# A change to a kernel

A Trainium2 kernel in Tile. Each change is traced through the code before it is run; then its result is given, and at the end why.

## The inputs

From the reference program:

~~~python
D_MODEL = 2048
BATCH = 1
SEQ = 256
DEPTH = 1
DEC_BATCH = 1
DEC_SEQ = 64
PAST_LEN = 512
CHUNK = 64
MIX_WIDTH = D_MODEL
CONV_CH = MIX_WIDTH // 2
CONV_GROUPS = 8
CONV_DW_WIDTH = 31
HEAD_DIM = 128
GDN_WIDTH = MIX_WIDTH - CONV_CH
GDN_HEADS = GDN_WIDTH // HEAD_DIM
SHORT_CONV = 4
FFN_DIM = 11 * D_MODEL // 4
FFN_CONV = 3
EPS = 1e-6
IN_COLS = 2 * CONV_CH + 4 * GDN_WIDTH + 2 * GDN_HEADS
kernel_name = "hymba_conformer_gdn_convffn_stream"
_drawn_inputs = setup_inputs
def setup_inputs(seed: int = 0) -> dict:
    key = jax.random.key(seed)
    ks = jax.random.split(key, 32)
    f32 = jnp.float32
    def nrm(k, shape, s):
        return jax.random.normal(k, shape, f32) * s
    L = DEPTH
    a_val = jax.random.uniform(ks[10], (L, GDN_HEADS), f32, 1.0, 16.0)
    dtv = jnp.exp(jax.random.uniform(ks[11], (L, GDN_HEADS), f32, math.log(1e-3), math.log(0.1)))
    dt_bias = dtv + jnp.log(-jnp.expm1(-dtv))
    return {
        "x_prompt": nrm(ks[0], (BATCH, SEQ, D_MODEL), 1.0),
        "x_sample": nrm(ks[1], (DEC_BATCH, DEC_SEQ, D_MODEL), 1.0),
        "state_conv": nrm(ks[2], (L, DEC_BATCH, CONV_DW_WIDTH - 1, CONV_CH), 0.5),
        "state_qkv_conv": nrm(ks[3], (L, DEC_BATCH, SHORT_CONV - 1, 3 * GDN_WIDTH), 1.0),
        "state_gdn": nrm(ks[4], (L, DEC_BATCH, GDN_HEADS, HEAD_DIM, HEAD_DIM), 0.1),
        "state_ffn_conv": nrm(ks[5], (L, DEC_BATCH, FFN_CONV - 1, 2 * FFN_DIM), 1.0),
        "g_pre_mix": 1.0 + nrm(ks[6], (L, D_MODEL), 0.05),
        "w_in": nrm(ks[7], (L, D_MODEL, IN_COLS), D_MODEL ** -0.5),
        "w_dw": nrm(ks[8], (L, CONV_DW_WIDTH, CONV_CH), CONV_DW_WIDTH ** -0.5),
        "b_dw": nrm(ks[9], (L, CONV_CH), 0.02),
        "gn_g": 1.0 + nrm(ks[12], (L, CONV_CH), 0.05),
        "gn_b": nrm(ks[13], (L, CONV_CH), 0.02),
        "w_sc": nrm(ks[14], (L, SHORT_CONV, 3 * GDN_WIDTH), SHORT_CONV ** -0.5),
        "a_log": jnp.log(a_val),
        "dt_bias": dt_bias,
        "onorm_g": 1.0 + nrm(ks[15], (L, HEAD_DIM), 0.05),
        "w_out": nrm(ks[16], (L, MIX_WIDTH, D_MODEL), MIX_WIDTH ** -0.5),
        "g_post_mix": 1.0 + nrm(ks[17], (L, D_MODEL), 0.05),
        "g_pre_ffn": 1.0 + nrm(ks[18], (L, D_MODEL), 0.05),
        "w_up": nrm(ks[19], (L, D_MODEL, 2 * FFN_DIM), D_MODEL ** -0.5),
        "w_ffn_dw": nrm(ks[20], (L, FFN_CONV, 2 * FFN_DIM), FFN_CONV ** -0.5),
        "b_ffn_dw": nrm(ks[21], (L, 2 * FFN_DIM), 0.02),
        "w_down": nrm(ks[22], (L, FFN_DIM, D_MODEL), FFN_DIM ** -0.5),
        "g_post_ffn": 1.0 + nrm(ks[23], (L, D_MODEL), 0.05),
    }
def setup_inputs(seed=0):
    import zlib
    import numpy as np
    out = dict(_drawn_inputs(seed))
    spreads = {}
    factors = {'gn_b': 4.5, 'b_ffn_dw': 3.484}
    for name, (base, spread) in spreads.items():
        noise = np.random.default_rng([zlib.crc32(name.encode()), seed]).standard_normal(out[name].shape)
        drawn = base * np.exp(spread * noise) if base else spread * noise
        out[name] = __import__('jax').numpy.asarray(drawn.astype(out[name].dtype))
    for name, factor in factors.items():
        out[name] = (out[name] * factor).astype(out[name].dtype)
    return out
~~~

## The kernel

This version passes the check below. Parts that the changes do not touch are left out, as marked.

~~~python
from contextlib import ExitStack
import numpy as np
import concourse.bass as bass
import concourse.tile as tile
from concourse import mybir
from concourse._compat import with_exitstack
F32 = mybir.dt.float32
F32R = mybir.dt.float32r
AF = mybir.ActivationFunctionType
ALU = mybir.AluOpType
AX = mybir.AxisListType
PSUM = bass.MemoryType.PSUM
DRAM = bass.MemoryType.DRAM
P = 128
D = 2048
KB = D // P
TP = 256
TS = 64
T = TP + TS
NH = 8
NFB = 44
NQ = 4
QB = NFB // NQ
EPS = 1e-6
HALF = 1024
PAR = {}
# ... lines 27 to 34 left out
NPAR = _o
NGV = 64
FPAR = {"w_f": (0, 88 * 3), "b_f": (88 * 3, 88), "s_ffn": (88 * 4, 88 * 2)}
NFP = 88 * 6
CST = {}
# ... lines 40 to 43 left out
NCST = _o
CHUNKS = ((0, 128), (128, 128), (259, 64))
def chunk_constants():
    i = np.arange(P)
    c = np.zeros((P, NCST), np.float32)
    def put(name, m):
        o, w = CST[name]
        c[:, o:o + w] = m
    put("ident", np.eye(P))
    put("tri", i[:, None] <= i[None, :])
    put("strict", i[:, None] > i[None, :])
    put("ones", 1.0)
    for name, b in (("m16", 16), ("m32", 32)):
        r, q = i[:, None] // b, i[None, :] // b
        put(name, (r % 2 == 0) & (q == r + 1))
    return c
@with_exitstack
def trunk_kernel(ctx, tc, ins, outs):
    nc = tc.nc
    V, S, G, PE = nc.vector, nc.scalar, nc.gpsimd, nc.tensor
    PRI_W = 600
    boost = [0]
    PRI_E = 3000
    const = ctx.enter_context(tc.tile_pool(name="const", bufs=1))
    wst = ctx.enter_context(tc.tile_pool(name="wst", bufs=3))
    wsp = ctx.enter_context(tc.tile_pool(name="wsp", bufs=3))
    act = ctx.enter_context(tc.tile_pool(name="act", bufs=1))
    small = ctx.enter_context(tc.tile_pool(name="small", bufs=2))
    ps_p = ctx.enter_context(tc.tile_pool(name="ps_p", bufs=2, space=PSUM))
    ps_t = ctx.enter_context(tc.tile_pool(name="ps_t", bufs=2, space=PSUM))
    ps_g = ctx.enter_context(tc.tile_pool(name="ps_g", bufs=4, space=PSUM))
    dram = ctx.enter_context(tc.tile_pool(name="dram", bufs=1, space=DRAM))
    par = const.tile([P, NPAR], F32, tag="par", name="par")
    cst = const.tile([P, NCST], F32, tag="cst", name="cst")
    gpar = const.tile([P, 16], F32, tag="gpar", name="gpar")
    def pv(name, a=None, b=None):
        o, w = PAR[name]
        if a is None:
            return par[:, o:o + w]
        return par[:, o + a:o + (a + 1 if b is None else b)]
    def cv(name, n=P, m=P):
        o, _ = CST[name]
        return cst[0:n, o:o + m]
    pre = []
    def load_dma(src):
        w = wst.tile([P, HALF], F32, tag="w", name="w")
        dst = w[:, 0:src.free_size()]
        if len(src.shape) == 3:
            dst = dst.rearrange("p (a f) -> p a f", a=src.shape[1])
        nc.sync.dma_start(dst, src)
        return w
    def load_split(src, width):
        with tc.high_priority(offset=boost[0]):
            w = pre.pop(0) if pre else load_dma(src)
            hi = wsp.tile([P, HALF], F32R, tag="whi", name="whi")
            lo = wsp.tile([P, HALF], F32R, tag="wlo", name="wlo")
            S.copy(hi[:, 0:width], w[:, 0:width])
            V.tensor_tensor(lo[:, 0:width], w[:, 0:width], hi[:, 0:width].bitcast(F32), ALU.subtract)
        return hi, lo
    def block_matmul(ps, src, rhs, nks):
        nk = sum(nks)
        k0 = 0
        for nk_part in nks:
            hi, lo = load_split(src[:, k0 * P:(k0 + nk_part) * P], nk_part * P)
            for j in range(nk_part):
                xh, xl = rhs(k0 + j)
                wh = hi[:, j * P:(j + 1) * P]
                PE.matmul(ps, wh, xh, start=(k0 + j == 0), stop=False)
                PE.matmul(ps, wh, xl, start=False, stop=False)
            for j in range(nk_part):
                xh, xl = rhs(k0 + j)
                PE.matmul(ps, lo[:, j * P:(j + 1) * P], xh, start=False, stop=(k0 + j == nk - 1))
            k0 += nk_part
    def split_act(hi, lo, x):
        S.copy(hi, x)
        V.tensor_tensor(lo, x, hi.bitcast(F32), ALU.subtract)
    nhalf = const.tile([P, 8], F32, tag="nhalf", name="nhalf")
    G.memset(nhalf, -0.5)
    warm = const.tile([P, 1], F32, tag="warm", name="warm")
    S.activation(warm, nhalf[:, 0:1], AF.Silu)
    rstat = const.tile([P, 4], F32, tag="rstat", name="rstat")
    G.memset(rstat, 1.0)
    def rstd_broadcast(accs):
        pst = ps_g.tile([P, 512], F32, tag="g", name="pst")
        for i, a in enumerate(accs):
            for c, (o, n) in enumerate(((0, 128), (128, 128), (256, 64))):
                PE.matmul(pst[0:n, c:c + 1], a[:, o:o + n], cv("ones", P, 1), start=(i == 0 and c == 0),
                          stop=(i == len(accs) - 1), skip_group_check=True)
        V.tensor_scalar(rstat[:, 0:2], pst[:, 0:2], 1.0 / D, EPS, ALU.mult, ALU.add)
        V.tensor_scalar(rstat[0:64, 2:3], pst[0:64, 2:3], 1.0 / D, EPS, ALU.mult, ALU.add)
        rr = small.tile([P, 3], F32, tag="rr", name="rr")
        G.tensor_tensor(rr, rstat[:, 0:3], nhalf[:, 0:3], ALU.pow)
        psb = ps_g.tile([P, 512], F32, tag="g", name="psb")
        for c, (o, n) in enumerate(((0, 128), (128, 128), (256, 64))):
            dg = small.tile([P, P], F32, tag="dg", name="dg")
            V.tensor_scalar(dg[0:n, 0:n], cv("ident", n, n), rr[0:n, c:c + 1], None, ALU.mult)
            PE.matmul(psb[:, o:o + n], cv("ones", n, P), dg[0:n, 0:n], start=True, stop=True)
        return psb[:, 0:T]
    hi_t = act.tile([P, KB, T], F32R, tag="hhi", name="hhi")
    lo_t = act.tile([P, KB, T], F32R, tag="hlo", name="hlo")
    rb = act.tile([P, T], F32, tag="rb", name="rb")
    b_hi, b_lo = [None] * KB, [None] * KB
    def split_mix(i, x):
        b_hi[i] = act.tile([P, T], F32R, tag=f"bh{i}", name=f"bh{i}")
        b_lo[i] = act.tile([P, T], F32R, tag=f"bl{i}", name=f"bl{i}")
        split_act(b_hi[i], b_lo[i], x)
    def hx(k):
        return hi_t[:, k, :], lo_t[:, k, :]
    pa = ctx.enter_context(ExitStack())
    with tc.tile_pool(name="xp", bufs=1) as xp:
        xt = [xp.tile([P, 4, T], F32, tag=f"x{i}", name=f"xt{i}") for i in range(4)]
        with tc.high_priority():
            nc.sync.dma_start(par[:, 0:NGV], ins["par"][:, 0:NGV])
            nc.sync.dma_start(xt[0][:, 0:2, :], ins["x"][:, 0:2, :])
            nc.sync.dma_start(xt[0][:, 2:4, :], ins["x"][:, 2:4, :])
            pre.append(load_dma(ins["w_in"][8][:, 0:HALF]))
            for i in range(1, 4):
                nc.sync.dma_start(xt[i], ins["x"][:, 4 * i:4 * i + 4, :])
            pre.append(load_dma(ins["w_in"][8][:, HALF:2 * HALF]))
            nc.sync.dma_start(cst, ins["cst"])
        nc.sync.dma_start(par[:, NGV:NPAR], ins["par"][:, NGV:NPAR])
        nc.sync.dma_start(gpar[:, 0:8], ins["a_log"].partition_broadcast(P))
        nc.sync.dma_start(gpar[:, 8:16], ins["dt_bias"].partition_broadcast(P))
        with tc.high_priority(offset=PRI_E):
            for k in range(KB):
                x = xt[k // 4][:, k % 4, :]
                g = pv("g1", k)
                S.activation(hi_t[:, k, :], x, AF.Identity, scale=g)
                V.scalar_tensor_tensor(lo_t[:, k, :], x, g, hi_t[:, k, :].bitcast(F32), ALU.mult, ALU.subtract)
                if k % 4 == 3:
                    i = k // 4
                    sq = xp.tile([P, 4, T], F32, tag=f"sq{i}", name=f"sq{i}")
                    if i % 2 == 0:
                        S.activation(sq, xt[i], AF.Square)
                    else:
                        G.tensor_tensor(sq, xt[i], xt[i], ALU.mult)
# ... lines 180 to 185 left out
        for b in (8, 0):
            ps = ps_p.tile([P, 512], F32, tag="p", name="ps_first")
            block_matmul(ps[:, 0:T], ins["w_in"][b], hx, (8, 8))
            first.append(ps)
        with tc.high_priority(offset=PRI_E):
            S.copy(rb, rstd_broadcast([sq0[:, 0, :], sq0[:, 1, :]]))
    boost[0] = PRI_W
    cb = pa.enter_context(tc.tile_pool(name="cb", bufs=2, reuse_waits="tile"))
    gd = pa.enter_context(tc.tile_pool(name="gd", bufs=2, reuse_waits="tile"))
    gate = {}
    def gates():
        wba_t = wst.tile([P, HALF], F32, tag="w", name="wba")
        wba = wba_t[:, 0:KB * 16].rearrange("p (k c) -> p k c", c=16)
        nc.sync.dma_start(wba, ins["w_ba"])
        psba = ps_p.tile([P, 512], F32, tag="p", name="psba")
        for hf in range(2):
            wz = wsp.tile([P, HALF], F32R, tag="whi", name="wz")
            wz3 = wz.rearrange("p (k c) -> p k c", c=P)
            G.memset(wz.bitcast(F32), 0.0)
            src = wba[:, hf * 8:(hf + 1) * 8, :]
            S.copy(wz3[:, :, 0:16], src)
            V.tensor_tensor(wz3[:, :, 16:32], src, wz3[:, :, 0:16].bitcast(F32), ALU.subtract)
            for j in range(8):
                k = hf * 8 + j
                PE.matmul(psba[:, 0:T], wz3[:, j, :], hi_t[:, k, :], start=(k == 0), stop=False)
                PE.matmul(psba[:, 0:T], wz3[:, j, :], lo_t[:, k, :], start=False, stop=(k == KB - 1))
        baT = cb.tile([32, T], F32, tag="sg", name="baT")
        V.tensor_tensor(baT, psba[0:32, 0:T], rb[0:32, :], ALU.mult)
        ba = const.tile([P, 3, 16], F32, tag="ba", name="ba")
        G.memset(ba, 0.0)
        pst = ps_t.tile([P, 512], F32, tag="t", name="pst_ba")
        for c, (o, n) in enumerate(((0, 128), (128, 128), (256, 64))):
            PE.transpose(pst[0:n, c * 32:(c + 1) * 32], baT[:, o:o + n], cv("ident", 32, 32))
            S.copy(ba[0:n, c, :], pst[0:n, c * 32:c * 32 + 16])
            V.tensor_tensor(ba[0:n, c, :], ba[0:n, c, :], pst[0:n, c * 32 + 16:c * 32 + 32], ALU.add)
        beta = const.tile([P, 3, NH], F32, tag="beta", name="beta")
        S.activation(beta, ba[:, :, 0:8], AF.Sigmoid)
        gt = const.tile([P, 3, NH], F32, tag="gt", name="gt")
        dtb = gpar[:, 8:16].unsqueeze(1).to_broadcast((P, 3, NH))
        ax = small.tile([P, 3, NH], F32, tag="ax", bufs=1, name="ax")
        V.tensor_tensor(ax, ba[:, :, 8:16], dtb, ALU.add)
        na = small.tile([P, 3, NH], F32, tag="na", bufs=1, name="na")
        V.scalar_tensor_tensor(na, ax, -1.0, ax, ALU.mult, ALU.min)
        ex = small.tile([P, 3, NH], F32, tag="ex", bufs=1, name="ex")
        S.activation(ex, na, AF.Exp)
        ea = small.tile([P, NH], F32, tag="ea", bufs=1, name="ea")
        S.activation(ea, gpar[:, 0:8], AF.Exp)
        sden = small.tile([P, 3, NH], F32, tag="sden", bufs=1, name="sden")
# ... lines 234 to 236 left out
        s2 = small.tile([P, 3, NH], F32, tag="s2", bufs=1, name="s2")
        V.tensor_tensor(s2, sden, sden, ALU.mult)
        pl = small.tile([P, 3, NH], F32, tag="pl", bufs=1, name="pl")
# ... lines 240 to 245 left out
        eG = const.tile([P, 3, NH], F32, tag="eG", name="eG")
        neG = const.tile([P, 3, NH], F32, tag="neG", name="neG")
        kdec = const.tile([P, 3, NH], F32, tag="kdec", name="kdec")
        eGl = const.tile([P, 3, NH], F32, tag="eGl", name="eGl")
        G.memset(eG, 1.0)
        G.memset(kdec, 1.0)
        E = [act.tile([P, T], F32, tag=f"bh{8 + h}", name=f"E{h}") for h in range(NH)]
        for c, (o, n) in enumerate(CHUNKS):
            psg = ps_g.tile([P, 512], F32, tag="g", name="psg")
# ... lines 255 to 263 left out
            for h0 in range(0, NH, w):
                rg = gd.tile([P, 512], F32, tag="np", name="rg")
                eg = gd.tile([P, 512], F32, tag="wtp", name="eg")
# ... lines 267 to 269 left out
                psd = ps_g.tile([P, 512], F32, tag="g", name="psd")
# ... lines 271 to 276 left out
    def emask(c, h):
        n = CHUNKS[c][1]
        return gate["E"][h][0:n, c * P:c * P + n]
    oT = [None] * NH
    nqkv = const.tile([P, 24, 2, 3], F32, tag="nqkv", name="nqkv")
    ubufs = [cb.tile([P, 380], F32, tag=f"ub{i}", bufs=1, name=f"ub{i}") for i in range(3)]
    for u in ubufs:
        G.memset(u[:, 0:30], 0.0)
    gvar = [const.tile([P, 3, 2], F32, tag=f"gvar{i}", name=f"gvar{i}") for i in range(2)]
    for t in gvar:
        G.memset(t, 1.0)
    def conv_block(b):
        if b == 0:
            psg_, psv = first
        else:
            psg_ = ps_p.tile([P, 512], F32, tag="p", name="psgate")
            block_matmul(psg_[:, 0:T], ins["w_in"][8 + b], hx, (8, 8))
        ub = ubufs[b % 3]
        with tc.high_priority(offset=PRI_E):
            sg = cb.tile([P, T], F32, tag="sg", name="sg")
# ... lines 297 to 299 left out
        if b:
            psv = ps_p.tile([P, 512], F32, tag="p", name="psv")
            block_matmul(psv[:, 0:T], ins["w_in"][b], hx, (8, 8))
        with tc.high_priority(offset=PRI_E):
# ... lines 304 to 308 left out
        cvt = cb.tile([P, 350], F32, tag="cvt", name="cvt")
# ... lines 310 to 312 left out
        pt = ps_t.tile([P, 512], F32, tag="t", name="pt_c")
        st = cb.tile([P, 3, 6], F32, tag="bst", name="bst")
# ... lines 315 to 320 left out
        rs = cb.tile([P, 3], F32, tag="grs", name="grs")
        G.tensor_scalar(rs, gv[:, :, 1], EPS, None, ALU.add)
        G.tensor_tensor(rs, rs, nhalf[:, 0:3], ALU.pow)
        nm = cb.tile([P, 3], F32, tag="gnm", name="gnm")
        V.scalar_tensor_tensor(nm, gv[:, :, 0], -1.0, rs, ALU.mult, ALU.mult)
        un = cb.tile([P, 3, P], F32, tag="un", bufs=1, name="un")
        pt2 = ps_t.tile([P, 512], F32, tag="t", name="pt_c2")
        for c, (o, n) in enumerate(ch):
            S.activation(un[0:n, c, :], pt[0:n, c * P:(c + 1) * P], AF.Identity, scale=rs[0:n, c:c + 1],
                         bias=nm[0:n, c:c + 1])
            PE.transpose(pt2[:, c * P:c * P + n], un[0:n, c, :], cv("ident", n, n))
        af = cb.tile([P, T], F32, tag="t320", name="af")
        S.activation(af, pt2[:, 0:T], AF.Silu, scale=pv("gn_g", b), bias=pv("gn_b", b))
        split_mix(b, af)
    qbufs = [cb.tile([P, 326], F32, tag=f"qb{i}", bufs=1, name=f"qb{i}") for i in range(3)]
    for u in qbufs:
        G.memset(u[:, 0:3], 0.0)
    NS = 2
    ssqs = [const.tile([P, 6], F32, tag=f"ssq{i}", name=f"ssq{i}") for i in range(4)]
    for t in ssqs:
        G.memset(t, 1.0)
    SCRP = 128 * 128 + 128
    SCRS = 64 * 64 + 64
    nscr_p = [dram.tile([4, SCRP], F32, tag=f"nsp{i}", name=f"nsp{i}") for i in range(2)]
    nscr_s = [dram.tile([2, SCRS], F32, tag=f"nss{i}", name=f"nss{i}") for i in range(2)]
    wscr_p = [dram.tile([8, SCRP], F32, tag=f"wsp{i}", name=f"wsp{i}") for i in range(2)]
    wscr_s = [dram.tile([4, SCRS], F32, tag=f"wss{i}", name=f"wss{i}") for i in range(2)]
    zt = wst.tile([P, HALF], F32, tag="w", name="zt")
# ... lines 349 to 352 left out
    def qkv_block(b, dst):
        psq = ps_p.tile([P, 512], F32, tag="p", name="psq")
        block_matmul(psq[:, 0:T], ins["w_in"][16 + b], hx, (8, 8))
        qb = qbufs[b // 8]
        with tc.high_priority(offset=PRI_E):
            G.tensor_copy(qb[:, 259:262], pv("s_qkv", b * 3, b * 3 + 3))
            V.tensor_tensor(qb[:, 3:259], psq[:, 0:TP], rb[:, 0:TP], ALU.mult)
            V.tensor_tensor(qb[:, 262:326], psq[:, TP:T], rb[:, TP:T], ALU.mult)
            G.tensor_copy(nqkv[:, b, 0, :], qb[:, 256:259])
            G.tensor_copy(nqkv[:, b, 1, :], qb[:, 323:326])
            cq = cb.tile([P, 323], F32, tag="cq", name="cq")
            S.activation(cq, qb[:, 0:323], AF.Identity, scale=pv("w_sc", b * 4))
            for t in range(1, 4):
                V.scalar_tensor_tensor(cq, qb[:, t:t + 323], pv("w_sc", b * 4 + t), cq, ALU.mult, ALU.add)
            S.activation(dst, cq, AF.Silu)
    def gdn_pre(h, st):
        s = h % NS
        kq = gd.tile([P, 2, 323], F32, tag="kq", bufs=4, name="kq")
        vT = gd.tile([P, 323], F32, tag="vT", bufs=1, name="vT")
        qkv_block(8 + h, kq[:, 0, :])
        qkv_block(h, kq[:, 1, :])
        qkv_block(16 + h, vT)
        ssq = ssqs[h % 4]
        tk = ps_t.tile([P, 512], F32, tag="t", name="tk")
        tq = ps_g.tile([P, 512], F32, tag="g", name="tq")
        tv = ps_t.tile([P, 512], F32, tag="t", name="tv")
        junk = gd.tile([P, P], F32, tag="junk", bufs=1, name="junk")
        for c, (o, n) in enumerate(CHUNKS):
            PE.transpose(tk[0:n, c * P:(c + 1) * P], kq[:, 0, o:o + n], cv("ident"))
            S.activation(junk[0:n, :], tk[0:n, c * P:(c + 1) * P], AF.Square, accum_out=ssq[0:n, c:c + 1])
        for c, (o, n) in enumerate(CHUNKS):
            PE.transpose(tq[0:n, c * P:(c + 1) * P], kq[:, 1, o:o + n], cv("ident"))
            S.activation(junk[0:n, :], tq[0:n, c * P:(c + 1) * P], AF.Square, accum_out=ssq[0:n, 3 + c:4 + c])
        for c, (o, n) in enumerate(CHUNKS):
            PE.transpose(tv[0:n, c * P:(c + 1) * P], vT[:, o:o + n], cv("ident"))
        sc = gd.tile([P, 6, 3], F32, tag=f"sc{s}", name="sc")
        tq6 = gd.tile([P, 6], F32, tag="tq6", name="tq6")
        V.tensor_scalar(tq6[:, 0:3], ssq[:, 0:3], EPS, None, ALU.add)
        V.tensor_scalar(tq6[:, 3:6], ssq[:, 3:6], EPS, float(P), ALU.add, ALU.mult)
        G.tensor_tensor(sc[:, 0:2, :].rearrange("p a b -> p (a b)"), tq6, nhalf[:, 0:6], ALU.pow)
        rk, rq, irk, snb, cc, skd = (sc[:, i, :] for i in range(6))
# ... lines 394 to 397 left out
        kd = gd.tile([P, 3, P], F32, tag="kd", bufs=4, name="kd")
        vh = gd.tile([P, 3, P], F32, tag="vh", bufs=4, name="vh")
        at = gd.tile([P, 3, P], F32, tag="at", bufs=4, name="at")
        for c, (o, n) in enumerate(CHUNKS):
            S.activation(kd[0:n, c, :], tk[0:n, c * P:(c + 1) * P], AF.Identity, scale=skd[0:n, c:c + 1])
            S.activation(vh[0:n, c, :], tv[0:n, c * P:(c + 1) * P], AF.Identity, scale=irk[0:n, c:c + 1])
            pk = ps_g.tile([P, 512], F32, tag="g", name="pk")
            PE.matmul(pk[0:n, 0:2 * n].rearrange("p (a b) -> p a b", a=2), kq[:, 0, o:o + n], kq[:, :, o:o + n],
                      start=True, stop=True)
            nd = st["np"][:, s * 2 + c, :] if c < 2 else st["ns"][:, s, :]
            V.scalar_tensor_tensor(nd, pk[0:n, 0:n], snb[0:n, c:c + 1], emask(c, h), ALU.mult, ALU.mult)
            V.scalar_tensor_tensor(at[0:n, c, 0:n], pk[0:n, n:2 * n], rk[0:n, c:c + 1], emask(c, h), ALU.mult, ALU.mult)
        st[s] = dict(kq=kq, kd=kd, vh=vh, at=at, sc=sc)
    def blocks(scr, n):
        nb = n // 16
        return scr.rearrange("a (b x) -> (a b) x", b=nb)[:, 0:16 * n] \
            .rearrange("a (r i) -> a r i", i=n)[:, :, 0:16]
    def base_inverse(bt, st):
        i = bt % 2
        nc.sync.dma_start(nscr_p[i][:, 0:16384].rearrange("a (p f) -> p a f", f=128), st["np"])
        nc.sync.dma_start(nscr_s[i][:, 0:4096].rearrange("a (p f) -> p a f", f=64), st["ns"])
        dn = gd.tile([40, 16, 16], F32, tag="dn", bufs=1, name="dn")
        nc.sync.dma_start(dn[0:32, :, :], blocks(nscr_p[i], 128))
        nc.sync.dma_start(dn[32:40, :, :], blocks(nscr_s[i], 64))
        wi = gd.tile([40, 16, 16], F32, tag="wi", bufs=1, name="wi")
        wt = gd.tile([40, 16, 16], F32, tag="wt", bufs=1, name="wt")
        tmp = gd.tile([40, 15, 15], F32, tag="tmp", bufs=1, name="tmp")
        G.memset(wi, 0.0)
        G.memset(wi.rearrange("p a b -> p (a b)")[:, 0:256:17], 1.0)
        for r in range(14, -1, -1):
            m = 15 - r
            V.tensor_tensor(tmp[:, 0:m, 0:m], wi[:, r + 1:16, r + 1:16],
                            dn[:, r, r + 1:16].unsqueeze(2).to_broadcast((40, m, m)), ALU.mult)
            V.tensor_reduce(wi[:, r, r + 1:16], tmp[:, 0:m, 0:m].rearrange("p s c -> p c s"), AX.X, ALU.add)
        V.tensor_copy(wt, wi.rearrange("p a b -> p b a"))
        nc.sync.dma_start(blocks(wscr_p[i], 128)[0:32], wi[0:32, :, :])
        nc.sync.dma_start(blocks(wscr_p[i], 128)[32:64], wt[0:32, :, :])
        nc.sync.dma_start(blocks(wscr_s[i], 64)[0:8], wi[32:40, :, :])
        nc.sync.dma_start(blocks(wscr_s[i], 64)[8:16], wt[32:40, :, :])
        wtp = gd.tile([P, 2, 4, P], F32, tag="wtp", name="wtp")
        wts = gd.tile([64, 2, 2, 64], F32, tag="wts", name="wts")
        nc.sync.dma_start(wtp.rearrange("p a b f -> p (a b) f"), wscr_p[i][:, 0:16384].rearrange("a (p f) -> p a f", f=128))
        nc.sync.dma_start(wts.rearrange("p a b f -> p (a b) f"), wscr_s[i][:, 0:4096].rearrange("a (p f) -> p a f", f=64))
        st["wtp"], st["wts"] = wtp, wts
    def full_inverse(N, W, TT, n):
        for name in ("m16", "m32"):
            nm = gd.tile([P, 2, P], F32, tag="nm", name="nm")
            G.tensor_tensor(nm[0:n, :, 0:n], N, cv(name, n, n).unsqueeze(1).to_broadcast((n, 2, n)), ALU.mult)
            pz = ps_g.tile([P, 512], F32, tag="g", name="pz")
            for a in range(2):
                PE.matmul(pz[0:n, a * n:(a + 1) * n], nm[0:n, a, 0:n], TT[:, a, :], start=True, stop=True)
            zs = gd.tile([P, 2 * P], F32, tag="zs", name="zs")
            S.copy(zs[0:n, 0:2 * n], pz[0:n, 0:2 * n])
            px = ps_g.tile([P, 512], F32, tag="g", name="px")
# ... lines 452 to 457 left out
        if n == P:
            pz = ps_g.tile([P, 512], F32, tag="g", name="pz")
            for a in range(2):
                PE.matmul(pz[64:128, a * 64:(a + 1) * 64], N[0:64, a, 64:128], TT[0:64, a, 0:64], start=True, stop=True)
            zs = gd.tile([P, 2 * P], F32, tag="zs", name="zs")
            S.copy(zs[64:128, 0:128], pz[64:128, 0:128])
            px = ps_g.tile([P, 512], F32, tag="g", name="px")
# ... lines 465 to 468 left out
    def levels(st):
        for s in range(NS):
            a, b = 2 * s, 2 * s + 2
            full_inverse(st["np"][:, a:b, :], st["wtp"][:, 0, a:b, :], st["wtp"][:, 1, a:b, :], P)
        full_inverse(st["ns"], st["wts"][:, 0, :, :], st["wts"][:, 1, :, :], 64)
    def gdn_post(h, st):
        s = h % NS
        d = st[s]
        kq, kd, vh, at, sc = d["kq"], d["kd"], d["vh"], d["at"], d["sc"]
        rk, rq, irk, snb, cc, skd = (sc[:, i, :] for i in range(6))
        s0 = gd.tile([P, P], F32, tag="s0", name="s0")
        nc.sync.dma_start(s0, ins["s_gdn"][h])
        ot = gd.tile([P, 3, P], F32, tag="ot", bufs=1, name="ot")
        so = gd.tile([P, 3], F32, tag="so", name="so")
        G.memset(so, 1.0)
        junk = gd.tile([P, P], F32, tag="junk", bufs=1, name="junk")
        state = None
        for c, (o, n) in ((0, CHUNKS[0]), (2, CHUNKS[2]), (1, CHUNKS[1])):
            W = st["wtp"][:, 0, s * 2 + c, :] if c < 2 else st["wts"][:, 0, s, :]
            if c == 0:
                rhs = vh[0:n, c, :]
                sprev = None
            else:
                sprev = state if c == 1 else s0
                ks = ps_g.tile([P, 512], F32, tag="g", name="ks")
                PE.matmul(ks[0:n, 0:P], kq[:, 0, o:o + n], sprev, start=True, stop=True)
                PE.matmul(ks[0:n, P:2 * P], kq[:, 1, o:o + n], sprev, start=True, stop=True)
                rh = gd.tile([P, P], F32, tag="rh", name="rh")
                V.scalar_tensor_tensor(rh[0:n, :], ks[0:n, 0:P], gate["neG"][0:n, c, h:h + 1], vh[0:n, c, :], ALU.mult, ALU.add)
                qs = gd.tile([P, P], F32, tag="qs", name="qs")
                S.activation(qs[0:n, :], ks[0:n, P:2 * P], AF.Identity, scale=gate["eG"][0:n, c, h:h + 1])
                rhs = rh[0:n, :]
            pvn = ps_g.tile([P, 512], F32, tag="g", name="pvn")
            PE.matmul(pvn[0:n, 0:P], W, rhs, start=True, stop=True)
            vn = gd.tile([P, P], F32, tag="vn", name="vn")
            S.activation(vn[0:n, :], pvn[0:n, 0:P], AF.Identity, scale=cc[0:n, c:c + 1])
            po = ps_g.tile([P, 512], F32, tag="g", name="po")
            PE.matmul(po[0:n, 0:P], at[0:n, c, 0:n], vn[0:n, :], start=True, stop=True)
            PE.matmul(po[:, P:2 * P], kd[0:n, c, :], vn[0:n, :], start=True, stop=True)
            sn = gd.tile([P, P], F32, tag=f"sn{min(c, 1)}", name="sn")
            if c == 0:
                S.copy(ot[0:n, c, :], po[0:n, 0:P])
                S.copy(sn, po[:, P:2 * P])
                state = sn
            else:
                V.tensor_tensor(ot[0:n, c, :], qs[0:n, :], po[0:n, 0:P], ALU.add)
                V.scalar_tensor_tensor(sn, sprev, gate["eGl"][:, c, h:h + 1], po[:, P:2 * P], ALU.mult, ALU.add)
                nc.sync.dma_start(outs["gdn_p" if c == 1 else "gdn_s"][h], sn)
            S.activation(junk[0:n, :], ot[0:n, c, :], AF.Square, accum_out=so[0:n, c:c + 1])
        t1 = gd.tile([P, 3], F32, tag="t1", name="t1")
        G.tensor_tensor(t1, rq, rq, ALU.mult)
        G.tensor_tensor(t1, t1, so, ALU.mult)
        G.tensor_scalar(t1, t1, 1.0 / P, EPS, ALU.mult, ALU.add)
        G.tensor_tensor(t1, t1, nhalf[:, 0:3], ALU.pow)
        G.tensor_tensor(t1, t1, rq, ALU.mult)
        pt = ps_t.tile([P, 512], F32, tag="t", name="pt_o")
        for c, (o, n) in enumerate(CHUNKS):
            S.activation(ot[0:n, c, :], ot[0:n, c, :], AF.Identity, scale=t1[0:n, c:c + 1])
            PE.transpose(pt[:, c * P:c * P + n], ot[0:n, c, :], cv("ident", n, n))
        oT[h] = act.tile([P, T], F32, tag=f"bl{8 + h}", name=f"oT{h}")
        S.activation(oT[h], pt[:, 0:T], AF.Identity, scale=pv("onorm", 0))
    def z_block(h):
        psz = ps_p.tile([P, 512], F32, tag="p", name="psz")
        block_matmul(psz[:, 0:T], ins["w_in"][40 + h], hx, (8, 8))
        zs = cb.tile([P, T], F32, tag="t320", name="zsil")
        with tc.high_priority(offset=PRI_E):
            V.tensor_tensor(zs, psz[:, 0:T], rb, ALU.mult)
            S.activation(zs, zs, AF.Silu)
        V.tensor_tensor(zs, zs, oT[h], ALU.mult)
        split_mix(8 + h, zs)
    plan = ("c0 g c1 h0 c2 h1 b0 c3 h2 c4 h3 b1 l0 p0 p1 c5 h4 c6 h5 b2 l1 p2 p3 c7 h6 h7 b3 l2 p4 p5 "
            "z0 z1 z2 z3 l3 p6 p7 z4 z5 z6 z7").split()
    sts = {}
    for step in plan:
# ... lines 543 to 545 left out
        elif kind == "g":
            with tc.high_priority(offset=PRI_E):
                gates()
        elif kind == "h":
            if i % NS == 0:
                sts[i // NS] = {
                    "np": gd.tile([P, 2 * NS, P], F32, tag="np", name="np"),
                    "ns": gd.tile([64, NS, 64], F32, tag="ns", name="ns"),
# ... lines 554 to 561 left out
        else:
            z_block(i)
    nc.sync.dma_start(outs["qkv"], nqkv)
    pa.close()
    pb = ctx.enter_context(ExitStack())
    res = pb.enter_context(tc.tile_pool(name="res", bufs=1, reuse_waits="tile"))
    fb = pb.enter_context(tc.tile_pool(name="fb", bufs=2, reuse_waits="tile"))
    x1 = res.tile([P, KB, T], F32, tag="x1", name="x1")
    y = res.tile([P, KB, T], F32, tag="y", name="y")
    fpar = res.tile([P, NFP], F32, tag="fpar", name="fpar")
    nffn = res.tile([P, 88, 2, 2], F32, tag="nffn", name="nffn")
    acc = res.tile([P, T], F32, tag="acc", name="acc")
    def fv(name, a, b=None):
        o, _ = FPAR[name]
        return fpar[:, o + a:o + (a + 1 if b is None else b)]
    def square_acc(k, x):
        if k == 0:
            S.activation(acc, x, AF.Square)
            return acc
        sq = fb.tile([P, T], F32, tag="sq", name="sq")
        S.activation(sq, x, AF.Square)
        if k < KB - 1:
            V.tensor_tensor(acc, acc, sq, ALU.add)
        return sq
    def bx(k):
        return b_hi[k], b_lo[k]
    for n in range(KB):
        psm = ps_p.tile([P, 512], F32, tag="p", name="psm")
        block_matmul(psm[:, 0:T], ins["w_out"][n], bx, (8, 8))
        with tc.high_priority(offset=PRI_E):
            last = square_acc(n, psm[:, 0:T])
            S.activation(y[:, n, :], psm[:, 0:T], AF.Identity, scale=pv("g2", n))
        if n == 0:
            nc.sync.dma_start(x1, ins["x"])
            nc.sync.dma_start(fpar, ins["fpar"])
    hi2 = act.tile([P, KB, T], F32R, tag="hhi", name="hhi2")
    lo2 = act.tile([P, KB, T], F32R, tag="hlo", name="hlo2")
    rb2 = act.tile([P, T], F32, tag="rb", name="rb2")
    sqs = []
    with tc.high_priority(offset=PRI_E):
        rb1 = rstd_broadcast([acc, last])
        for k in range(KB):
            V.tensor_tensor(y[:, k, :], y[:, k, :], rb1, ALU.mult)
            V.tensor_tensor(x1[:, k, :], x1[:, k, :], y[:, k, :], ALU.add)
            g = pv("g3", k)
            S.activation(hi2[:, k, :], x1[:, k, :], AF.Identity, scale=g)
            V.scalar_tensor_tensor(lo2[:, k, :], x1[:, k, :], g, hi2[:, k, :].bitcast(F32), ALU.mult, ALU.subtract)
            S.activation(y[:, k, :], x1[:, k, :], AF.Square)
            sqs.append(y[:, k, :])
    def hx2(k):
        return hi2[:, k, :], lo2[:, k, :]
    fbufs = [fb.tile([P, 324], F32, tag=f"fbuf{i}", bufs=1, name=f"fbuf{i}") for i in range(4)]
    for u in fbufs:
        G.memset(u[:, 0:2], 0.0)
    def up_group():
        pss = [ps_p.tile([P, 512], F32, tag="p", name="psu") for _ in range(2)]
        pss += [ps_t.tile([P, 512], F32, tag="t", name="psu") for _ in range(2)]
        src = ins["w_up"][0:4].rearrange("a p f -> p a f")
        for kk in range(KB // 2):
            hi, lo = load_split(src[:, :, kk * 256:(kk + 1) * 256], HALF)
            for part, wt in (("h", hi), ("l", lo)):
# ... lines 623 to 633 left out
    with tc.high_priority(offset=PRI_E):
        S.copy(rb2, rstd_broadcast(sqs))
    def up_block(b, buf, out):
        if b in first:
            psu = first[b]
        else:
            psu = ps_p.tile([P, 512], F32, tag="p", name="psu")
            block_matmul(psu[:, 0:T], ins["w_up"][2 * (b % NFB) + b // NFB], hx2, (8, 8))
        with tc.high_priority(offset=PRI_E):
# ... lines 643 to 651 left out
    for q in range(NQ):
        gh = [act.tile([P, T], F32R, tag=f"bh{j}", name=f"gh{j}") for j in range(QB)]
        gl = [act.tile([P, T], F32R, tag=f"bl{j}", name=f"gl{j}") for j in range(QB)]
        for j in range(QB):
            b = q * QB + j
            cg = fb.tile([P, 322], F32, tag="cg", name="cg")
            cu = fb.tile([P, 322], F32, tag="cu", name="cu")
# ... lines 659 to 662 left out
            gg = fb.tile([P, T], F32, tag="gg", name="gg")
# ... lines 664 to 666 left out
        def gx(k):
            return gh[k], gl[k]
        for n in range(KB):
            psd = ps_p.tile([P, 512], F32, tag="p", name="psdn")
# ... lines 671 to 687 left out
def pack(inputs):
    f = {k: np.asarray(v) for k, v in inputs.items()}
    def fm(a):
        a = a.reshape(-1, a.shape[-1])
        r, c = a.shape
        return a.reshape(r, c // P, P).transpose(2, 1, 0).reshape(P, -1)
    def wtile(w, n):
        return np.ascontiguousarray(w.reshape(KB, P, n, P).transpose(2, 1, 0, 3)).reshape(n, P, KB * P)
    x = np.concatenate([f["x_prompt"][0], f["x_sample"][0]], axis=0)
    w_in = f["w_in"][0]
    par = np.concatenate([
# ... lines 699 to 701 left out
    ], axis=1)
    fpar = np.concatenate([fm(f["w_ffn_dw"][0]), fm(f["b_ffn_dw"]), fm(f["state_ffn_conv"][0, 0])], axis=1)
    return {
        "x": np.ascontiguousarray(x.reshape(T, KB, P).transpose(2, 1, 0)),
        "par": np.ascontiguousarray(par),
        "fpar": np.ascontiguousarray(fpar),
        "cst": chunk_constants(),
        "a_log": f["a_log"].reshape(1, 8),
        "dt_bias": f["dt_bias"].reshape(1, 8),
        "w_ba": np.ascontiguousarray(w_in[:, 6144:].reshape(KB, P, 16).transpose(1, 0, 2)),
        "w_in": wtile(w_in[:, :6144], 48),
        "w_out": wtile(f["w_out"][0], 16),
        "w_up": np.ascontiguousarray(
            wtile(f["w_up"][0], 2 * NFB).reshape(2, NFB, P, KB * P).transpose(1, 0, 2, 3)).reshape(2 * NFB, P, KB * P),
        "w_down": np.ascontiguousarray(
            f["w_down"][0].reshape(NQ, QB, P, KB, P).transpose(0, 3, 2, 1, 4)).reshape(NQ, KB, P, QB * P),
        "s_gdn": np.ascontiguousarray(f["state_gdn"][0, 0]),
    }
OUTS = {
    "y": (P, KB, T),
    "conv": (P, 8, 2, 30),
    "qkv": (P, 24, 2, 3),
# ... lines 724 to 727 left out
def unpack(r):
    y = r["y"].transpose(2, 1, 0).reshape(T, D)
    def st(a, i):
        a = a[:, :, i, :].transpose(2, 1, 0)
        return np.ascontiguousarray(a.reshape(1, 1, a.shape[0], -1))
    return (
        np.ascontiguousarray(y[:TP])[None], np.ascontiguousarray(y[TP:])[None],
        st(r["conv"], 0), st(r["qkv"], 0), r["gdn_p"][None, None], st(r["ffn"], 0),
        st(r["conv"], 1), st(r["qkv"], 1), r["gdn_s"][None, None], st(r["ffn"], 1),
    )
def kernel(**inputs):
    import concourse.bacc as bacc
    from concourse.bass_utils import run_bass_kernel_spmd
    arrays = pack(inputs)
    nc = bacc.Bacc("TRN2", target_bir_lowering=False, num_devices=1)
    ins = {k: nc.dram_tensor(f"in_{k}", v.shape, mybir.dt.from_np(v.dtype), kind="ExternalInput").ap()
           for k, v in arrays.items()}
    outs = {k: nc.dram_tensor(f"out_{k}", s, F32, kind="ExternalOutput").ap() for k, s in OUTS.items()}
    with tile.TileContext(nc) as tc:
        trunk_kernel(tc, ins, outs)
    r = run_bass_kernel_spmd(nc, [{f"in_{k}": v for k, v in arrays.items()}], core_ids=[0])
    return unpack({k: r.results[0][f"out_{k}"] for k in OUTS})
~~~

## The check

Each version is built for the chip and then run in the instruction-level simulator with its race detector on. The run must end, and the outputs must be finite and agree with the reference within bounds. A version can fail by a data race, a semaphore race, a deadlock, NaN or inf, wrong values, a read of memory that it has not written, or a refusal by the build. The simulator fills memory that was never written with NaN and refuses most reads of bytes that still belong to an earlier tile. Tile gives a tile its slot at its first write; tiles of one tag take their slots in the order in which the code first writes them, while other ready work may be reordered; a deadlock over slots is found when the kernel is built.

## Change 1, to the kernel above

~~~diff
--- before.py
+++ after.py
@@ -42,6 +42,8 @@
     CST[_n] = (_o, _w)
     _o += _w
 NCST = _o
+K1 = 12
+KORDER = (0, 1, 2, 3, 4, 5, 8, 9, 10, 11, 12, 13, 6, 7, 14, 15)
 CHUNKS = ((0, 128), (128, 128), (259, 64))
 def chunk_constants():
     i = np.arange(P)
@@ -139,8 +141,8 @@
             V.tensor_scalar(dg[0:n, 0:n], cv("ident", n, n), rr[0:n, c:c + 1], None, ALU.mult)
             PE.matmul(psb[:, o:o + n], cv("ones", n, P), dg[0:n, 0:n], start=True, stop=True)
         return psb[:, 0:T]
-    hi_t = act.tile([P, KB, T], F32R, tag="hhi", name="hhi")
-    lo_t = act.tile([P, KB, T], F32R, tag="hlo", name="hlo")
+    hi_t = [act.tile([P, T], F32R, tag=f"hh{k}", name=f"hh{k}") for k in range(KB)]
+    lo_t = [act.tile([P, T], F32R, tag=f"hl{k}", name=f"hl{k}") for k in range(KB)]
     rb = act.tile([P, T], F32, tag="rb", name="rb")
     b_hi, b_lo = [None] * KB, [None] * KB
     def split_mix(i, x):
@@ -148,7 +150,7 @@
         b_lo[i] = act.tile([P, T], F32R, tag=f"bl{i}", name=f"bl{i}")
         split_act(b_hi[i], b_lo[i], x)
     def hx(k):
-        return hi_t[:, k, :], lo_t[:, k, :]
+        return hi_t[k], lo_t[k]
     pa = ctx.enter_context(ExitStack())
     with tc.tile_pool(name="xp", bufs=1) as xp:
         xt = [xp.tile([P, 4, T], F32, tag=f"x{i}", name=f"xt{i}") for i in range(4)]
@@ -168,8 +170,8 @@
             for k in range(KB):
                 x = xt[k // 4][:, k % 4, :]
                 g = pv("g1", k)
-                S.activation(hi_t[:, k, :], x, AF.Identity, scale=g)
-                V.scalar_tensor_tensor(lo_t[:, k, :], x, g, hi_t[:, k, :].bitcast(F32), ALU.mult, ALU.subtract)
+                S.activation(hi_t[k], x, AF.Identity, scale=g)
+                V.scalar_tensor_tensor(lo_t[k], x, g, hi_t[k].bitcast(F32), ALU.mult, ALU.subtract)
                 if k % 4 == 3:
                     i = k // 4
                     sq = xp.tile([P, 4, T], F32, tag=f"sq{i}", name=f"sq{i}")
@@ -207,8 +209,8 @@
             V.tensor_tensor(wz3[:, :, 16:32], src, wz3[:, :, 0:16].bitcast(F32), ALU.subtract)
             for j in range(8):
                 k = hf * 8 + j
-                PE.matmul(psba[:, 0:T], wz3[:, j, :], hi_t[:, k, :], start=(k == 0), stop=False)
-                PE.matmul(psba[:, 0:T], wz3[:, j, :], lo_t[:, k, :], start=False, stop=(k == KB - 1))
+                PE.matmul(psba[:, 0:T], wz3[:, j, :], hi_t[k], start=(k == 0), stop=False)
+                PE.matmul(psba[:, 0:T], wz3[:, j, :], lo_t[k], start=False, stop=(k == KB - 1))
         baT = cb.tile([32, T], F32, tag="sg", name="baT")
         V.tensor_tensor(baT, psba[0:32, 0:T], rb[0:32, :], ALU.mult)
         ba = const.tile([P, 3, 16], F32, tag="ba", name="ba")
@@ -329,7 +331,7 @@
             S.activation(un[0:n, c, :], pt[0:n, c * P:(c + 1) * P], AF.Identity, scale=rs[0:n, c:c + 1],
                          bias=nm[0:n, c:c + 1])
             PE.transpose(pt2[:, c * P:c * P + n], un[0:n, c, :], cv("ident", n, n))
-        af = cb.tile([P, T], F32, tag="t320", name="af")
+        af = cb.tile([P, T], F32, tag="t320", bufs=3, name="af")
         S.activation(af, pt2[:, 0:T], AF.Silu, scale=pv("gn_g", b), bias=pv("gn_b", b))
         split_mix(b, af)
     qbufs = [cb.tile([P, 326], F32, tag=f"qb{i}", bufs=1, name=f"qb{i}") for i in range(3)]
@@ -373,16 +375,17 @@
         qkv_block(h, kq[:, 1, :])
         qkv_block(16 + h, vT)
         ssq = ssqs[h % 4]
+        kd = gd.tile([P, 3, P], F32, tag="kd", bufs=4, name="kd")
+        vh = gd.tile([P, 3, P], F32, tag="vh", bufs=4, name="vh")
         tk = ps_t.tile([P, 512], F32, tag="t", name="tk")
         tq = ps_g.tile([P, 512], F32, tag="g", name="tq")
         tv = ps_t.tile([P, 512], F32, tag="t", name="tv")
-        junk = gd.tile([P, P], F32, tag="junk", bufs=1, name="junk")
         for c, (o, n) in enumerate(CHUNKS):
             PE.transpose(tk[0:n, c * P:(c + 1) * P], kq[:, 0, o:o + n], cv("ident"))
-            S.activation(junk[0:n, :], tk[0:n, c * P:(c + 1) * P], AF.Square, accum_out=ssq[0:n, c:c + 1])
+            S.activation(kd[0:n, c, :], tk[0:n, c * P:(c + 1) * P], AF.Square, accum_out=ssq[0:n, c:c + 1])
         for c, (o, n) in enumerate(CHUNKS):
             PE.transpose(tq[0:n, c * P:(c + 1) * P], kq[:, 1, o:o + n], cv("ident"))
-            S.activation(junk[0:n, :], tq[0:n, c * P:(c + 1) * P], AF.Square, accum_out=ssq[0:n, 3 + c:4 + c])
+            S.activation(vh[0:n, c, :], tq[0:n, c * P:(c + 1) * P], AF.Square, accum_out=ssq[0:n, 3 + c:4 + c])
         for c, (o, n) in enumerate(CHUNKS):
             PE.transpose(tv[0:n, c * P:(c + 1) * P], vT[:, o:o + n], cv("ident"))
         sc = gd.tile([P, 6, 3], F32, tag=f"sc{s}", name="sc")
@@ -395,8 +398,6 @@
         G.tensor_tensor(cc, rk, gate["beta"][:, :, h], ALU.mult)
         V.scalar_tensor_tensor(snb, cc, -1.0, rk, ALU.mult, ALU.mult)
         G.tensor_tensor(skd, rk, gate["kdec"][:, :, h], ALU.mult)
-        kd = gd.tile([P, 3, P], F32, tag="kd", bufs=4, name="kd")
-        vh = gd.tile([P, 3, P], F32, tag="vh", bufs=4, name="vh")
         at = gd.tile([P, 3, P], F32, tag="at", bufs=4, name="at")
         for c, (o, n) in enumerate(CHUNKS):
             S.activation(kd[0:n, c, :], tk[0:n, c * P:(c + 1) * P], AF.Identity, scale=skd[0:n, c:c + 1])
@@ -420,7 +421,6 @@
         nc.sync.dma_start(dn[0:32, :, :], blocks(nscr_p[i], 128))
         nc.sync.dma_start(dn[32:40, :, :], blocks(nscr_s[i], 64))
         wi = gd.tile([40, 16, 16], F32, tag="wi", bufs=1, name="wi")
-        wt = gd.tile([40, 16, 16], F32, tag="wt", bufs=1, name="wt")
         tmp = gd.tile([40, 15, 15], F32, tag="tmp", bufs=1, name="tmp")
         G.memset(wi, 0.0)
         G.memset(wi.rearrange("p a b -> p (a b)")[:, 0:256:17], 1.0)
@@ -429,11 +429,11 @@
             V.tensor_tensor(tmp[:, 0:m, 0:m], wi[:, r + 1:16, r + 1:16],
                             dn[:, r, r + 1:16].unsqueeze(2).to_broadcast((40, m, m)), ALU.mult)
             V.tensor_reduce(wi[:, r, r + 1:16], tmp[:, 0:m, 0:m].rearrange("p s c -> p c s"), AX.X, ALU.add)
-        V.tensor_copy(wt, wi.rearrange("p a b -> p b a"))
+        V.tensor_copy(dn, wi.rearrange("p a b -> p b a"))
         nc.sync.dma_start(blocks(wscr_p[i], 128)[0:32], wi[0:32, :, :])
-        nc.sync.dma_start(blocks(wscr_p[i], 128)[32:64], wt[0:32, :, :])
+        nc.sync.dma_start(blocks(wscr_p[i], 128)[32:64], dn[0:32, :, :])
         nc.sync.dma_start(blocks(wscr_s[i], 64)[0:8], wi[32:40, :, :])
-        nc.sync.dma_start(blocks(wscr_s[i], 64)[8:16], wt[32:40, :, :])
+        nc.sync.dma_start(blocks(wscr_s[i], 64)[8:16], dn[32:40, :, :])
         wtp = gd.tile([P, 2, 4, P], F32, tag="wtp", name="wtp")
         wts = gd.tile([64, 2, 2, 64], F32, tag="wts", name="wts")
         nc.sync.dma_start(wtp.rearrange("p a b f -> p (a b) f"), wscr_p[i][:, 0:16384].rearrange("a (p f) -> p a f", f=128))
@@ -481,7 +481,6 @@
         ot = gd.tile([P, 3, P], F32, tag="ot", bufs=1, name="ot")
         so = gd.tile([P, 3], F32, tag="so", name="so")
         G.memset(so, 1.0)
-        junk = gd.tile([P, P], F32, tag="junk", bufs=1, name="junk")
         state = None
         for c, (o, n) in ((0, CHUNKS[0]), (2, CHUNKS[2]), (1, CHUNKS[1])):
             W = st["wtp"][:, 0, s * 2 + c, :] if c < 2 else st["wts"][:, 0, s, :]
@@ -514,7 +513,7 @@
                 V.tensor_tensor(ot[0:n, c, :], qs[0:n, :], po[0:n, 0:P], ALU.add)
                 V.scalar_tensor_tensor(sn, sprev, gate["eGl"][:, c, h:h + 1], po[:, P:2 * P], ALU.mult, ALU.add)
                 nc.sync.dma_start(outs["gdn_p" if c == 1 else "gdn_s"][h], sn)
-            S.activation(junk[0:n, :], ot[0:n, c, :], AF.Square, accum_out=so[0:n, c:c + 1])
+            S.activation(vn[0:n, :], ot[0:n, c, :], AF.Square, accum_out=so[0:n, c:c + 1])
         t1 = gd.tile([P, 3], F32, tag="t1", name="t1")
         G.tensor_tensor(t1, rq, rq, ALU.mult)
         G.tensor_tensor(t1, t1, so, ALU.mult)
@@ -527,17 +526,20 @@
             PE.transpose(pt[:, c * P:c * P + n], ot[0:n, c, :], cv("ident", n, n))
         oT[h] = act.tile([P, T], F32, tag=f"bl{8 + h}", name=f"oT{h}")
         S.activation(oT[h], pt[:, 0:T], AF.Identity, scale=pv("onorm", 0))
+    zT = [None] * NH
     def z_block(h):
         psz = ps_p.tile([P, 512], F32, tag="p", name="psz")
         block_matmul(psz[:, 0:T], ins["w_in"][40 + h], hx, (8, 8))
-        zs = cb.tile([P, T], F32, tag="t320", name="zsil")
+        zT[h] = act.tile([P, T], F32, tag=f"bh{8 + h}", name=f"zT{h}")
         with tc.high_priority(offset=PRI_E):
-            V.tensor_tensor(zs, psz[:, 0:T], rb, ALU.mult)
-            S.activation(zs, zs, AF.Silu)
-        V.tensor_tensor(zs, zs, oT[h], ALU.mult)
-        split_mix(8 + h, zs)
-    plan = ("c0 g c1 h0 c2 h1 b0 c3 h2 c4 h3 b1 l0 p0 p1 c5 h4 c6 h5 b2 l1 p2 p3 c7 h6 h7 b3 l2 p4 p5 "
-            "z0 z1 z2 z3 l3 p6 p7 z4 z5 z6 z7").split()
+            V.tensor_tensor(zT[h], psz[:, 0:T], rb, ALU.mult)
+            S.activation(zT[h], zT[h], AF.Silu)
+    def mix_head(h):
+        zo = cb.tile([P, T], F32, tag="t320", bufs=3, name="zo")
+        V.tensor_tensor(zo, zT[h], oT[h], ALU.mult)
+        split_mix(8 + h, zo)
+    plan = ("c0 g h0 z0 h1 z1 b0 h2 c1 l0 p0 p1 z2 h3 c2 b1 z3 h4 c3 l1 p2 p3 z4 h5 c4 b2 "
+            "z5 h6 c5 l2 p4 p5 z6 h7 z7 b3 c6 c7 l3 p6 p7").split()
     sts = {}
     for step in plan:
         kind, i = step[0], int(step[1:] or 0)
@@ -559,9 +561,19 @@
             base_inverse(i, sts[i])
         elif kind == "p":
             gdn_post(i, sts[i // NS])
+            mix_head(i)
         else:
             z_block(i)
     nc.sync.dma_start(outs["qkv"], nqkv)
+    def bx(k):
+        return b_hi[KORDER[k]], b_lo[KORDER[k]]
+    m = []
+    for n in range(KB):
+        psm = ps_p.tile([P, 512], F32, tag="p", name="psm")
+        block_matmul(psm[:, 0:T], ins["w_out1"][n], bx, (6, 6))
+        m.append(act.tile([P, T], F32, tag=f"hl{n}", name=f"m{n}"))
+        with tc.high_priority(offset=PRI_E):
+            S.copy(m[n], psm[:, 0:T])
     pa.close()
     pb = ctx.enter_context(ExitStack())
     res = pb.enter_context(tc.tile_pool(name="res", bufs=1, reuse_waits="tile"))
@@ -570,12 +582,16 @@
     y = res.tile([P, KB, T], F32, tag="y", name="y")
     fpar = res.tile([P, NFP], F32, tag="fpar", name="fpar")
     nffn = res.tile([P, 88, 2, 2], F32, tag="nffn", name="nffn")
-    acc = res.tile([P, T], F32, tag="acc", name="acc")
+    nc.sync.dma_start(x1, ins["x"])
+    nc.sync.dma_start(fpar, ins["fpar"])
+    acc = None
     def fv(name, a, b=None):
         o, _ = FPAR[name]
         return fpar[:, o + a:o + (a + 1 if b is None else b)]
     def square_acc(k, x):
+        nonlocal acc
         if k == 0:
+            acc = fb.tile([P, T], F32, tag="acc", name="acc")
             S.activation(acc, x, AF.Square)
             return acc
         sq = fb.tile([P, T], F32, tag="sq", name="sq")
@@ -583,33 +599,39 @@
         if k < KB - 1:
             V.tensor_tensor(acc, acc, sq, ALU.add)
         return sq
-    def bx(k):
-        return b_hi[k], b_lo[k]
-    for n in range(KB):
-        psm = ps_p.tile([P, 512], F32, tag="p", name="psm")
-        block_matmul(psm[:, 0:T], ins["w_out"][n], bx, (8, 8))
-        with tc.high_priority(offset=PRI_E):
-            last = square_acc(n, psm[:, 0:T])
-            S.activation(y[:, n, :], psm[:, 0:T], AF.Identity, scale=pv("g2", n))
-        if n == 0:
-            nc.sync.dma_start(x1, ins["x"])
-            nc.sync.dma_start(fpar, ins["fpar"])
-    hi2 = act.tile([P, KB, T], F32R, tag="hhi", name="hhi2")
-    lo2 = act.tile([P, KB, T], F32R, tag="hlo", name="hlo2")
+    nk2 = KB - K1
+    for n0 in range(0, KB, 2):
+        hi, lo = load_split(ins["w_out2"][n0:n0 + 2].rearrange("a p f -> p a f"), HALF)
+        for n in (n0, n0 + 1):
+            psm = ps_p.tile([P, 512], F32, tag="p", name="psm2")
+            for j in range(nk2):
+                xh, xl = bx(K1 + j)
+                o = ((n - n0) * nk2 + j) * P
+                PE.matmul(psm[:, 0:T], hi[:, o:o + P], xh, start=(j == 0), stop=False)
+                PE.matmul(psm[:, 0:T], hi[:, o:o + P], xl, start=False, stop=False)
+                PE.matmul(psm[:, 0:T], lo[:, o:o + P], xh, start=False, stop=(j == nk2 - 1))
+            with tc.high_priority(offset=PRI_E):
+                V.tensor_tensor(m[n], m[n], psm[:, 0:T], ALU.add)
+                last = square_acc(n, m[n])
+                S.activation(m[n], m[n], AF.Identity, scale=pv("g2", n))
     rb2 = act.tile([P, T], F32, tag="rb", name="rb2")
-    sqs = []
+    hi2, lo2 = [], []
     with tc.high_priority(offset=PRI_E):
         rb1 = rstd_broadcast([acc, last])
         for k in range(KB):
-            V.tensor_tensor(y[:, k, :], y[:, k, :], rb1, ALU.mult)
-            V.tensor_tensor(x1[:, k, :], x1[:, k, :], y[:, k, :], ALU.add)
+            V.tensor_tensor(m[k], m[k], rb1, ALU.mult)
+            V.tensor_tensor(x1[:, k, :], x1[:, k, :], m[k], ALU.add)
             g = pv("g3", k)
-            S.activation(hi2[:, k, :], x1[:, k, :], AF.Identity, scale=g)
-            V.scalar_tensor_tensor(lo2[:, k, :], x1[:, k, :], g, hi2[:, k, :].bitcast(F32), ALU.mult, ALU.subtract)
-            S.activation(y[:, k, :], x1[:, k, :], AF.Square)
-            sqs.append(y[:, k, :])
+            hi2.append(act.tile([P, T], F32R, tag=f"hh{k}", name=f"hi2_{k}"))
+            lo2.append(act.tile([P, T], F32R, tag=f"hl{k}", name=f"lo2_{k}"))
+            S.activation(hi2[k], x1[:, k, :], AF.Identity, scale=g)
+            V.scalar_tensor_tensor(lo2[k], x1[:, k, :], g, hi2[k].bitcast(F32), ALU.mult, ALU.subtract)
+    with tc.high_priority(offset=PRI_E - 200):
+        for k in range(KB):
+            last = square_acc(k, x1[:, k, :])
+        sqs = [acc, last]
     def hx2(k):
-        return hi2[:, k, :], lo2[:, k, :]
+        return hi2[k], lo2[k]
     fbufs = [fb.tile([P, 324], F32, tag=f"fbuf{i}", bufs=1, name=f"fbuf{i}") for i in range(4)]
     for u in fbufs:
         G.memset(u[:, 0:2], 0.0)
@@ -695,6 +717,7 @@
         return np.ascontiguousarray(w.reshape(KB, P, n, P).transpose(2, 1, 0, 3)).reshape(n, P, KB * P)
     x = np.concatenate([f["x_prompt"][0], f["x_sample"][0]], axis=0)
     w_in = f["w_in"][0]
+    w_out = wtile(f["w_out"][0].reshape(KB, P, D)[list(KORDER)].reshape(D, D), 16)
     par = np.concatenate([
         fm(f["g_pre_mix"]), fm(f["g_post_mix"]), fm(f["g_pre_ffn"]), fm(f["g_post_ffn"]),
         fm(f["w_dw"][0]), fm(f["b_dw"]), fm(f["gn_g"]), fm(f["gn_b"]),
@@ -710,7 +733,8 @@
         "dt_bias": f["dt_bias"].reshape(1, 8),
         "w_ba": np.ascontiguousarray(w_in[:, 6144:].reshape(KB, P, 16).transpose(1, 0, 2)),
         "w_in": wtile(w_in[:, :6144], 48),
-        "w_out": wtile(f["w_out"][0], 16),
+        "w_out1": np.ascontiguousarray(w_out[:, :, :K1 * P]),
+        "w_out2": np.ascontiguousarray(w_out[:, :, K1 * P:]),
         "w_up": np.ascontiguousarray(
             wtile(f["w_up"][0], 2 * NFB).reshape(2, NFB, P, KB * P).transpose(1, 0, 2, 3)).reshape(2 * NFB, P, KB * P),
         "w_down": np.ascontiguousarray(
~~~

### Trace

1. Hunks in order.
- `K1 = 12` and `KORDER`: order of the 16 contraction blocks of `w_out`.
- `hi_t`, `lo_t` become 16 tiles each, tags `hh{k}`, `hl{k}` in `act` (bufs=1); `hx`, the first split and `gates` index them.
- `af`: tag `t320` gets bufs=3.
- `gdn_pre`: `junk` removed; Square outputs go to `kd`, `vh`, whose `tile()` calls move up.
- `base_inverse`: `wt` removed, the transpose lands in `dn`.
- `gdn_post`: Square output goes to `vn`.
- `z_block`: writes `zT[h]` under tag `bh{8+h}` in `act`; new `mix_head`; new plan; `mix_head(i)` after each `p` step.
- First half of the output projection before `pa.close()`, results in `m[n]`, tag `hl{n}`.
- `x1`, `fpar` loads move up; `acc` becomes an `fb` tile; second half uses `w_out2`; `hi2`, `lo2` take tags `hh{k}`, `hl{k}`; `sqs = [acc, last]`.
- `pack`: `w_out` permuted and split.

2. Who uses tag `bh{8+h}`? Three tiles, in a pool with one slot per tag:
- `E = [act.tile([P, T], F32, tag=f"bh{8 + h}", ...)]` in `gates`, first written at step `g`. The writing lines (267 to 276) are left out, but `emask` returns `gate["E"][h]`, and its reads are printed.
- `zT[h] = act.tile(..., tag=f"bh{8 + h}")`, first written at step `z{h}`.
- `b_hi[8+h]` in `split_mix(8 + h, zo)`, first written at step `p{h}`.

The slot passes E, zT, b_hi only if each is fully read before the next one's first write can be needed.

3. Is `E[h]` released before `zT[h]`? Its printed readers are the two `scalar_tensor_tensor` calls with `emask(c, h)` in `gdn_pre(h)`. Plan positions: h0 z0, h1 z1, h2 ... z2, h3 ... z3, h4 ... z4, h5 ... z5, then "z5 h6 ... z6 h7 z7". Each `z{h}` follows `h{h}`. `gdn_pre` reads no `zT`, so `zT[h]` waits only for work that does not depend on it.

4. Is `zT[h]` written before `mix_head(h)` reads it? z0, z1 precede p0, p1; z2, z3 precede p2, p3; z4, z5 precede p4, p5; z6, z7 precede p6, p7. All names are defined in time.

5. Does `mix_head` need two tiles of one tag at once? `V.tensor_tensor(zo, zT[h], oT[h], ALU.mult)` is the last read of `zT[h]` (bh{8+h}) and of `oT[h]` (bl{8+h}); its output `zo` is tag `t320`. Then `S.copy(hi, x)` takes bh{8+h} and the subtract takes bl{8+h}, reading `zo` and `hi`. Both slots are free after the multiply. `zo` needs a `t320` slot; earlier holders (`af`, `zo`) are read only by their own `split_mix`. `af` of block b writes bh{b}, bl{b} with b < 8, tags with no earlier holder. No cycle forms through these tags.

6. Held PSUM. `first` holds both `ps_p` slots (bufs=2); c0 is still the first plan step and consumes them (lines 297 to 308 left out), then `g` takes `psba`. The order "c0 g" equals the old one up to c1, and `h0` needs only `gate`, written in `g`.

7. Slot counts in `gd` under the new plan. `kq`, `kd`, `vh`, `at` have 4 slots. Sequence: h0 h1 h2 (3 live), p0 p1 (1), h3 h4 (3), p2 p3 (1), h5 h6 (3), p4 p5 (1), h7 (2). At most 3. `sc{s}`, 2 slots: sc0 holds h0, h2; p0 frees h0 before h4; p2 before h6. sc1 holds h1; p1 precedes h3, p3 precedes h5. `np`/`ns`, 2 slots, opened at h0, h2, h4, h6, last read at l0 to l3: l0 precedes h4, l1 precedes h6. `wtp`/`wts`, 2 slots, written b0 to b3, last read p1, p3, p5, p7: p1 precedes b1, p3 precedes b2. `ssqs[h % 4]` are persistent tiles with tracked dependencies. Every count fits.

8. Scratch reuse. `kd[0:n, c, :]` and `vh[0:n, c, :]` receive squares, then the Identity activations overwrite exactly the same ranges before `gdn_post` reads them; the sums go to `ssq` by `accum_out`. `vn[0:n, :]` is overwritten by the Square after both `po` matmuls have read it: the Square reads `ot`, which depends on the first matmul, and Tile's write-after-read edge covers the `kd` matmul. `vn` is new each chunk. `dn` is last read at r = 0, then `V.tensor_copy(dn, ...)` writes all [40, 16, 16] from `wi`, a different tile; the DMAs read it afterwards. Values are unchanged.

9. First projection half. `bx(k)` for k = 0..11 gives blocks 0-5 and 8-13. `w_out1[n]` has 12·128 = 1536 columns; `nks = (6, 6)` loads [0:768] and [768:1536], each within `HALF`. `pack` permutes row blocks by the same `KORDER`, so column group k matches `bx(k)`. `start` at k = 0, `stop` at k = 11.

10. Does `m[n]` on tag `hl{n}` block? It waits for every reader of `lo_t[n]`: `gates` and all `hx` matmuls. The last are c6 and c7, after z7 and b3. Could the scheduler run `psm` early and fill both `ps_p` slots while c7 still needs one? Tiles of tag `p` are first written in code order, so c7's `psgate` and `psv` get slots before any `psm`. Their matmuls finish, `lo_t[n]` is released, and `S.copy(m[n], ...)` frees `psm`. The weight tags `w`, `whi`, `wlo` follow the same order.

11. Second half. `w_out2[n0:n0+2]` as "p a f" is [128, 2, 512], free size 1024, handled by the 3-D branch of `load_dma`. Offsets: n = n0, j = 0..3 gives 0..384; n = n0+1 gives 512..896, ending at 1024. `bx(12..15)` gives blocks 6, 7, 14, 15, all written by p7. The add has one PSUM input. Squares are taken from the full sum before the `g2` scaling in place, both on ScalarE and tracked on `m[n]`.

12. Tail. `lo2[k]` takes `hl{k}` after `m[k]`'s last read, the `x1` add, which its own input depends on anyway. `hi2[k]` takes `hh{k}`, long free. The second `square_acc` pass opens a new `acc` (second slot), adds k = 1..14 and returns k = 15 as `last`; the sum covers 16 blocks. `y` is no longer written here; its first write lies in lines 671 to 687, left out.

13. Space per partition. Mixing phase: `t320` +1280 B, `junk` −512 B, `wt` −1024 B, net −256 B; 16 × 1280 B equals the old 20480 B tiles. FFN phase: `acc` goes from 1280 to 2560 B, with the mixing pools closed. Growth is small; the total cannot be formed.

14. No fault was found on printed lines. The riskiest new access is `S.copy(m[n], psm)` into the `hl{n}` slot while `psm` holds a `ps_p` bank; the code order of tag `p` writes, with c6 and c7 ahead of the `psm` loop, closes it. Residual risk: the unprinted first use of `y` and scheduler slot pressure. The forecast is a pass.

Verdict before the run: it passes the check (chance of passing: 72 in 100).

### Result

The version passed the check.

## Why change 1 passed

A near version deadlocked:

~~~text
DeadlockException: Deadlock detected!
Tile wi_2574 (needed by I-2576, InstMemset from kernel.py::425) is waiting for a slot of tag 'wi' (without tag= or offset=, a tile's tag is its name) of pool 'gd' (bufs=1); all of that tag's slots are held by wi_1219.
Tile so_3247 (needed by I-3248, InstMemset from kernel.py::483) is waiting for a slot of tag 'so' (without tag= or offset=, a tile's tag is its name) of pool 'gd' (bufs=2); all of that tag's slots are held by so_1899, so_1974.
Tile psba_376 (needed by I-381, InstMatmult from kernel.py::212) is waiting for a slot of tag 'p' of pool 'ps_p' (bufs=2); all of that tag's slots are held by ps_first_188, ps_first_245.
[cut]
~~~

From that version to this one:

~~~diff
--- before.py
+++ after.py
@@ -539,5 +539,5 @@
         V.tensor_tensor(zo, zT[h], oT[h], ALU.mult)
         split_mix(8 + h, zo)
-    plan = ("g h0 z0 h1 z1 b0 c0 h2 c1 l0 p0 p1 z2 h3 c2 b1 z3 h4 c3 l1 p2 p3 z4 h5 c4 b2 "
+    plan = ("c0 g h0 z0 h1 z1 b0 h2 c1 l0 p0 p1 z2 h3 c2 b1 z3 h4 c3 l1 p2 p3 z4 h5 c4 b2 "
             "z5 h6 c5 l2 p4 p5 z6 h7 z7 b3 c6 c7 l3 p6 p7").split()
     sts = {}
~~~

A reordering of the plan can break this kernel, and the position of `c0` decides the case. Before the plan starts, `for b in (8, 0):` fills both slots of tag `p` in `ps_p` (bufs=2) with two `ps_first` tiles. They are handed on only by `psg_, psv = first` in `conv_block(0)`. The rule: a tile gets no slot while all slots of its tag are held, as the message shows, and holders are released only after their last use, read or write. This version opens with "c0 g", as the passing kernel did, so in code order both banks are read before `gates` writes `psba`.

The near version opens with "g h0 z0 h1 z1 b0 c0". Its message shows `psba_376` waiting for tag `p`, held by `ps_first_188` and `ps_first_245`. The message is cut and does not name the closing edge. Likely c0's readers sit behind earlier steps through a shared tag: `baT` in `gates` takes tag `sg` before c0's `sg`, and `baT` needs `psba`. The waits on `wi` and `so` are likely downstream.

The shared tags `bh{8+h}` and `hl{n}` hold because each `z{h}` follows `h{h}`, and c6, c7 precede the `psm` loop. The chip: not run.

The trace in hindsight. Step 6 decided it: both `ps_p` slots are held by `first`, and c0 stands ahead of `g`; the near version's message confirms that risk. Step 14 ranked the `m[n]` copy above it.

Step 7's "p1 precedes b1, p3 precedes b2" is true and is more than two slots need: b2 needs b0's slot, freed at p1, and b3 needs b1's, freed at p3. Both hold. Step 7 leaves out two holders of its tags: `gates` takes `np` for `rg` and `wtp` for `eg`, ahead of h0. Step 2 is false in "Three tiles": `gh[j]` in the FFN loop, with j up to 10, also takes tags bh8 to bh10. That use comes after the mixing phase, so the order E, zT, b_hi stands.

Steps 2 and 6 rested on left-out lines, the writes of `E` and the reads of `first`. The pass settles the first write of `y`, in the simulator only, and the space.

To carry over. When a plan of steps is reordered, list the tiles written before the plan that fill all slots of a tag, and check that their reader comes ahead of the first step that takes a new tile of that tag.
